# A change to a kernel

A Trainium2 kernel in Tile. Each change is traced through the code before it is run; then its result is given, and at the end why.

## The reference

~~~python
import math
import jax, jax.numpy as jnp
from jax import lax
import numpy as np
D_MODEL = 1024
BATCH = 1
SEQ = 2048
DEPTH = 1
MEM_LEN = 256
ATT_WIDTH = D_MODEL // 2
HEAD_DIM = 64
N_ATT_HEADS = ATT_WIDTH // HEAD_DIM
CONV_WIDTH = D_MODEL - ATT_WIDTH
CONV_K = 3
DILATED_PATTERNS = ((128, 1), (512, 4), (2048, 16))
N_MEM_HEADS = 4
MEM_HEAD_DIM = D_MODEL // N_MEM_HEADS
D_FF = 4 * D_MODEL
NORM_EPS = 1e-6
NEG_INF = -1e30
IN_COLS = 3 * ATT_WIDTH + 3 * CONV_WIDTH
kernel_name = "hybrid_dilated_attn_shortconv_block"
def rms_norm(x, g):
    xf = x.astype(jnp.float32)
    y = xf * lax.rsqrt(jnp.mean(xf * xf, axis=-1, keepdims=True) + NORM_EPS)
    return (y * g.astype(jnp.float32)).astype(x.dtype)
def dilated_window_attention(q, k, v, window, dilation):
    b, s, h, e = q.shape
    steps = window // dilation
    span = steps * dilation
    s_pad = -(-s // span) * span
    nb = s_pad // span
    pad = ((0, 0), (0, s_pad - s), (0, 0), (0, 0))
    def blocks(t):
        return jnp.pad(t, pad).reshape(b, nb, steps, dilation, h, e)
    def with_prev(t):
        prev = jnp.pad(t, ((0, 0), (1, 0), (0, 0), (0, 0), (0, 0), (0, 0)))[:, :-1]
        return jnp.concatenate([prev, t], axis=2)
    qb = blocks(q)
    kk = with_prev(blocks(k))
    vv = with_prev(blocks(v))
    scale = 1.0 / math.sqrt(e)
    scores = jnp.einsum('bnqrhe,bnkrhe->bnrhqk', qb, kk).astype(jnp.float32) * scale
    i = jnp.arange(steps)[:, None]
    j = jnp.arange(2 * steps)[None, :]
    band = (j >= i) & (j <= i + steps)
    has_prev = (jnp.arange(nb) > 0)[:, None, None]
    valid = band[None] & (has_prev | (j[None] >= steps))
    scores = jnp.where(valid[None, :, None, None], scores, NEG_INF)
    lse = jax.nn.logsumexp(scores, axis=-1)
    p = jnp.exp(scores - lse[..., None]).astype(v.dtype)
    o = jnp.einsum('bnrhqk,bnkrhe->bnqrhe', p, vv)
    o = o.reshape(b, s_pad, h, e)[:, :s]
    lse = jnp.transpose(lse, (0, 1, 4, 2, 3)).reshape(b, s_pad, h)[:, :s]
    return o, lse
def short_gated_conv(bg, cg, xc, conv_w):
    u = cg * xc
    up = jnp.pad(u, ((0, 0), (CONV_K - 1, 0), (0, 0)))
    s = u.shape[1]
    conv = sum(up[:, tap:tap + s] * conv_w[tap] for tap in range(CONV_K))
    return bg * conv
def hybrid_mixer(h, w_in, conv_w, g_attn_out, g_conv_out, w_out):
    b, s, _ = h.shape
    proj = h @ w_in
    q, k, v, bg, cg, xc = jnp.split(proj, 6, axis=-1)
    q = q.reshape(b, s, N_ATT_HEADS, HEAD_DIM)
    k = k.reshape(b, s, N_ATT_HEADS, HEAD_DIM)
    v = v.reshape(b, s, N_ATT_HEADS, HEAD_DIM)
    outs, lses = [], []
    for window, dilation in DILATED_PATTERNS:
        o, lse = dilated_window_attention(q, k, v, window, dilation)
        outs.append(o)
        lses.append(lse)
    mix_w = jax.nn.softmax(jnp.stack(lses, axis=0), axis=0)
    attn = jnp.einsum('pbsh,pbshe->bshe', mix_w, jnp.stack(outs, axis=0).astype(jnp.float32))
    attn = attn.astype(h.dtype).reshape(b, s, ATT_WIDTH)
    conv = short_gated_conv(bg, cg, xc, conv_w)
    merged = jnp.concatenate([rms_norm(attn, g_attn_out), rms_norm(conv, g_conv_out)], axis=-1)
    return merged @ w_out
def memory_cross_attention(h, mem_n, w_q_mem, w_kv_mem, w_o_mem):
    b, s, _ = h.shape
    q = (h @ w_q_mem).reshape(b, s, N_MEM_HEADS, MEM_HEAD_DIM)
    kv = mem_n @ w_kv_mem
    k, v = jnp.split(kv, 2, axis=-1)
    k = k.reshape(b, MEM_LEN, N_MEM_HEADS, MEM_HEAD_DIM)
    v = v.reshape(b, MEM_LEN, N_MEM_HEADS, MEM_HEAD_DIM)
    scores = jnp.einsum('bshe,bmhe->bhsm', q, k).astype(jnp.float32) / math.sqrt(MEM_HEAD_DIM)
    p = jax.nn.softmax(scores, axis=-1).astype(v.dtype)
    o = jnp.einsum('bhsm,bmhe->bshe', p, v).reshape(b, s, D_MODEL)
    return o @ w_o_mem
def squared_relu_mlp(h, w_up, w_down):
    a = jax.nn.relu(h @ w_up)
    return (a * a) @ w_down
def setup_inputs(seed: int = 0) -> dict:
    key = jax.random.key(seed)
    ks = jax.random.split(key, 17)
    f32 = jnp.float32
    def dense(k, fan_in, shape, gain=1.0):
        return jax.random.normal(k, shape, f32) * (gain * fan_in ** -0.5)
    def gain(k, n):
        return 1.0 + 0.02 * jax.random.normal(k, (n,), f32)
    return {
        "x": jax.random.normal(ks[0], (BATCH, SEQ, D_MODEL), f32),
        "mem": jax.random.normal(ks[1], (BATCH, MEM_LEN, D_MODEL), f32),
        "g_mix": gain(ks[2], D_MODEL),
        "w_in": dense(ks[3], D_MODEL, (D_MODEL, IN_COLS)),
        "conv_w": dense(ks[4], CONV_K, (CONV_K, CONV_WIDTH)),
        "g_attn_out": gain(ks[5], ATT_WIDTH),
        "g_conv_out": gain(ks[6], CONV_WIDTH),
        "w_out": dense(ks[7], D_MODEL, (D_MODEL, D_MODEL), 0.5),
        "g_xattn": gain(ks[8], D_MODEL),
        "g_mem": gain(ks[9], D_MODEL),
        "w_q_mem": dense(ks[10], D_MODEL, (D_MODEL, D_MODEL)),
        "w_kv_mem": dense(ks[11], D_MODEL, (D_MODEL, 2 * D_MODEL)),
        "w_o_mem": dense(ks[12], D_MODEL, (D_MODEL, D_MODEL), 0.5),
        "g_mlp": gain(ks[13], D_MODEL),
        "w_up": dense(ks[14], D_MODEL, (D_MODEL, D_FF)),
        "w_down": dense(ks[15], D_FF, (D_FF, D_MODEL), 0.5),
        "g_final": gain(ks[16], D_MODEL),
    }
def reference(x, mem, g_mix, w_in, conv_w, g_attn_out, g_conv_out, w_out,
              g_xattn, g_mem, w_q_mem, w_kv_mem, w_o_mem,
              g_mlp, w_up, w_down, g_final):
    for _ in range(DEPTH):
        x = x + hybrid_mixer(rms_norm(x, g_mix), w_in, conv_w, g_attn_out, g_conv_out, w_out)
        x = x + memory_cross_attention(rms_norm(x, g_xattn), rms_norm(mem, g_mem),
                                       w_q_mem, w_kv_mem, w_o_mem)
        x = x + squared_relu_mlp(rms_norm(x, g_mlp), w_up, w_down)
    return rms_norm(x, g_final)
_drawn_inputs = setup_inputs
def setup_inputs(seed=0):
    import zlib
    import numpy as np
    out = dict(_drawn_inputs(seed))
    spreads = {}
    factors = {'g_mix': 3.424,
     'g_attn_out': 8.0,
     'g_conv_out': 8.0,
     'g_xattn': 8.0,
     'g_mem': 8.0,
     'g_mlp': 4.941,
     'g_final': 2.866}
    for name, (base, spread) in spreads.items():
        noise = np.random.default_rng([zlib.crc32(name.encode()), seed]).standard_normal(out[name].shape)
        drawn = base * np.exp(spread * noise) if base else spread * noise
        out[name] = __import__('jax').numpy.asarray(drawn.astype(out[name].dtype))
    for name, factor in factors.items():
        out[name] = (out[name] * factor).astype(out[name].dtype)
    return out
~~~

## The kernel

This version passes the check below. Parts that the changes do not touch are left out, as marked.

~~~python
import concourse.bass as bass
from concourse import mybir
F32 = mybir.dt.float32
F32R = mybir.dt.float32r
AF = mybir.ActivationFunctionType
OP = mybir.AluOpType
AX = mybir.AxisListType
PSUM = bass.MemoryType.PSUM
T, D, FF, J = 2048, 1024, 4096, 256
KC = D // 128
NTB = T // 512
HT = 1024
EPS = 1e-6
NEG = -1e30
NPAGE, NW, NS = 20, 6, 10
def f(ap):
    return ap.bitcast(F32)
class Later:
    def __init__(self):
        self.t, self.n, self.todo = 0, 0, []
    def at(self, d, fn, *args):
        self.todo.append((self.t + d, self.n, fn, args))
        self.n += 1
    def tick(self):
        self.t += 1
        due = sorted(x for x in self.todo if x[0] <= self.t)
        self.todo = [x for x in self.todo if x[0] > self.t]
        for _, _, fn, args in due:
            fn(*args)
    def flush(self):
        while self.todo:
            self.tick()
def body(tc, a, out):
    with tc.manual_schedule():
        _body(tc, a, out)
def _body(tc, a, out):
    nc = tc.nc
    pe, dve, act, pool, sp = nc.tensor, nc.vector, nc.scalar, nc.gpsimd, nc.sync
    cp = tc.alloc_tile_pool(name="const", bufs=1)
    dp = tc.alloc_tile_pool(name="dram", bufs=1, space=bass.MemoryType.DRAM)
    mp = tc.alloc_tile_pool(name="main", bufs=1)
    pp = tc.alloc_tile_pool(name="psum", bufs=1, space=PSUM)
    lt = Later()
    later, tick = lt.at, lt.tick
    def page(shape, dt=F32):
        return mp.tile(shape, dt, name="pg", tag="pg", bufs=NPAGE)
    def w4(shape, dt=F32):
        return mp.tile(shape, dt, name="w4", tag="w4", bufs=NW)
    def s2(shape, dt=F32):
        return mp.tile(shape, dt, name="s2", tag="s2", bufs=NS)
    def bank(shape=(128, 512)):
        return pp.tile(list(shape), F32, name="ps", tag="ps", bufs=8)
    def const(name, shape):
        t = cp.tile(shape, F32, name=name)
        sp.dma_start(t, a[name])
        return t
    vd = dp.tile([3, T, 512], F32, name="vd")
    qkd = dp.tile([4, 4, 128, T], F32, name="qkd")
    bgd = dp.tile([NTB, 128, 4, 512], F32, name="bgd")
    ud = dp.tile([2, 128, 4, 512], F32, name="ud")
    cvd = dp.tile([4, 128, T], F32, name="cvd")
    atd = dp.tile([4, 128, T], F32, name="atd")
    x1d = dp.tile([KC, 128, T], F32, name="x1d")
    aqd = dp.tile([2, 2, 128, 4, 512], F32, name="aqd")
    wbd = dp.tile([2, 2, 128, 4, 512], F32, name="wbd")
    ptd = dp.tile([2, 2, 2, 128, 4, 512], F32, name="ptd")
    x2d = dp.tile([KC, 128, T], F32, name="x2d")
    memd = dp.tile([128, KC, J], F32, name="memd")
    mzd = dp.tile([4, 2, 3, 2, T], F32, name="mzd")
    btd = dp.tile([4, 3, 2, T], F32, name="btd")
    def split(hi, lo, src, eng=None):
        act.activation(hi, src, AF.Copy)
        (eng or dve).tensor_tensor(lo, src, f(hi), OP.subtract)
    def mm3(ps, items):
        n = len(items)
        for i, (wh, wl, xh, xl) in enumerate(items):
            pe.matmul(ps, wh, xh, start=i == 0, stop=False)
            pe.matmul(ps, wh, xl, start=False, stop=False)
            pe.matmul(ps, wl, xh, start=False, stop=i == n - 1)
    def rsqrt(dst, src, n, width):
        tmp = cp.tile([128, 32], F32, name="tmp", bufs=2)
        ms, s, r, t = (tmp[:, i * n:(i + 1) * n] for i in range(4))
        dve.tensor_scalar(ms, src, 1.0 / width, EPS, OP.mult, OP.add)
        act.activation(s, ms, AF.Sqrt)
        dve.reciprocal(r, s)
        dve.tensor_tensor(t, r, r, OP.mult)
        dve.tensor_tensor(t, t, ms, OP.mult)
        dve.tensor_scalar(t, t, -0.5, 1.5, OP.mult, OP.add)
        dve.tensor_tensor(dst, r, t, OP.mult)
    def rows(acc):
        st = bank()
        n = acc.shape[1] // 128
        for j in range(n):
            pe.matmul(st[:, j:j + 1], acc[:, j * 128:j * 128 + 128], ones, start=True, stop=True)
        return st[:, :n]
    def bcast(r):
        rb = bank()
        n = r.shape[1]
        for j in range(n):
            pe.transpose(rb[:, j * 128:j * 128 + 128], r[:, j:j + 1].to_broadcast([128, 128]), ident)
        return rb[:, :n * 128]
    def rvec():
        return cp.tile([128, 8], F32, name="rvec", bufs=4)
    def addsq(acc, c, eng=None):
        if acc is None:
            acc = s2([128, c.shape[1]])
            act.activation(acc, c, AF.Square)
            return acc
        sq = s2([128, c.shape[1]])
        act.activation(sq, c, AF.Square)
        (eng or pool).tensor_tensor(acc, acc, sq, OP.add)
        return acc
    class Weights:
        def __init__(self, srcs, deep):
            self.srcs, self.deep, self.raw, self.hl = srcs, deep, {}, {}
        def load(self, i):
            if i >= len(self.srcs) or i in self.raw:
                return
            i -= i % 2
            t = page([128, 2, KC, 128])
            for j in range(2):
                self.raw[i + j] = t[:, j]
                sp.dma_start(t[:, j], self.srcs[i + j].rearrange("p (k c) -> p k c", k=KC))
        def split(self, i):
            if i < len(self.srcs) and i not in self.hl:
                self.load(i)
                self.hl[i] = w4([128, KC, 128], F32R), w4([128, KC, 128], F32R)
                for j, e in enumerate((dve if i else pool, pool)):
                    split(*(t_[:, 4 * j:4 * j + 4] for t_ in (*self.hl[i], self.raw[i])), e)
        def get(self, i):
            for d in range(2 + self.deep):
                self.split(i + d)
            for d in range(2, 5):
                self.load(i + d)
            return self.hl[i]
    order = (1, 2, 6, 7, 4, 5, 3)
    QUAD = [(0, 0), (0, 1), (1, 0), (1, 1)]
    DST = {1: (0, 0), 2: (0, 0), 6: (0, 1), 7: (1, 1), 4: (1, 0), 5: (1, 1), 3: (0, 1)}
    DONE = (2, 4, 5, 3)
    KIND = ["ux", "qk"] * 2 + [None] * 2 + ["w", "w", "s", "s", "o", "o"] + ["up", "down"] * 8
    NS_ = len(KIND)
    KEEP = [kd in ("ux", "qk", "up") for kd in KIND]
    BQ = [{} for g in range(NS_)]
    WQ, WP, OP_, S2_, TS, C = {}, {}, {}, {}, {}, {}
    LOOK = 4
    bk, pss, OUT = {}, {}, {}
    WSUM = ({3: (-2, -1, 4, 5), 2: (-2, -1, 4, 5), 1: (14, 15, 16, 17), 4: (18, 19, 20, 21)},
            {3: (-2, -1, 2, 4), 2: (-2, 0, 3, 5), 1: (10, 13, 14, 17), 4: (18, 19, 20, 21)})
    OSUM = ({3: (0, 1, 2, 3), 2: (0, 1, 2, 3), 4: (6, 7, 8, 9), 1: (10, 11, 12, 13)},
# ... lines 150 to 165 left out
    def w_hi(n):
        g, r = divmod(n, 28)
        p, m = order[r // 4], r % 4
        src = S2_[m] if p in (6, 3) else WQ[g, *{1: (0, 0), 2: (0, 1), 7: (0, 0), 4: (1, 1), 5: (1, 0)}[p]][:, m]
        WP[n] = t_ = w4([128, 2, 4, 128], F32R)
        hi, lo = (t_[:, l].rearrange("p k c -> p (k c)") for l in range(2))
        act.activation(hi, src, AF.Copy)
        WP["lo", n] = lo, src, hi
    def w_lo(n, eng):
        lo, src, hi = WP.pop(("lo", n))
        eng.tensor_tensor(lo, src, f(hi), OP.subtract)
    def w_sum(g, i, m):
        a11, a12, a21, a22 = (WQ[g, i_, j][:, m] for i_, j in QUAD)
        if i == 3:
            dve.tensor_tensor(a11, a11, a21, OP.subtract)
        if i == 2:
            S2_[m] = s2([128, 512])
            dve.tensor_tensor(S2_[m], a22, a11, OP.subtract)
        if i == 1:
            dve.tensor_tensor(a21, a21, a22, OP.add)
        if i == 4:
            dve.tensor_tensor(S2_[m], a12, S2_[m], OP.subtract)
    def o_sum(g, i, k):
        b11, b12, b21, b22 = (BQ[g][q][:, k] for q in QUAD)
        if KEEP[g]:
            x, y, op = {3: (b12, b11, OP.subtract), 4: (b21, b12, OP.subtract), 1: (b22, b12, OP.subtract)}[i]
            to = TS[g, i, k] = s2([128, 512])
        else:
            x, y, op, to = {3: (b22, b12, OP.subtract, b12), 2: (b11, b12, OP.add, b11),
                            4: (b21, b11, OP.subtract, b21), 1: (b22, b11, OP.subtract, b11)}[i]
        dve.tensor_tensor(to, x, y, op)
# ... lines 197 to 210 left out
    def o_lo(o, k, eng):
        lo, src, hi = OP_.pop(("lo", o, k))
        eng.tensor_tensor(lo, src, f(hi), OP.subtract)
    plan, post = {}, {}
    def put(n, *job):
        plan.setdefault(n, []).append(job)
    def after(n, *job):
        post.setdefault(n, []).append(job)
    def w_eng(n):
        g = n // 28
        return dve if n % 4 == 1 and (KIND[g] in ("ux", "up", "down") and g != 19 or g == 10) else pool
    steps = [n for n in range(NS_ * 28) if KIND[n // 28]]
    W0 = 6 * 28
    for n in steps:
        put(W0 + (-2, -1, 0, 0)[n - W0] if W0 <= n < W0 + 4 else n - LOOK, w_hi, n)
        if n % 4 == 0:
            for k in range(4):
                put(n - 4 + k // 2, o_hi, n // 4, k)
    for n in steps:
        put(W0 + (-1, 0, 0, 1)[n - W0] if W0 <= n < W0 + 4 else n - LOOK + 1, w_lo, n, w_eng(n))
        if n % 4 == 0:
            for k in range(4):
                put(n - 3 + k // 2, o_lo, n // 4, k, dve)
    for g in range(NS_):
        if KIND[g]:
            for fn, tab in ((w_sum, WSUM[KEEP[g]]), (o_sum, OSUM[KEEP[g]])):
                for i, ds in tab.items():
                    for m, d in enumerate(ds):
                        if g == 6 and i in (2, 3):
                            d = (1, 2, 4, 5)[m] if fn is w_sum else (3, 3, 4, 4)[m]
                        put(28 * g + d, fn, g, i, m)
        if KIND[g] and g + 1 < NS_ and KIND[g + 1]:
            for d, q in ((13, (0, 0)), (19, (1, 1)), (21, (1, 0)), (22, (0, 1))):
                after(28 * g + d, w_load, g + 1, *q)
    def ahead(n):
        for fn, *args in plan.pop(n, ()):
            fn(*args)
    def behind(n):
        for fn, *args in post.pop(n, ()):
            fn(*args)
    def done(n):
        g, r = divmod(n, 28)
        OUT[KIND[g]](g, order[r // 4], r % 4, pss.pop(n))
    def step(n, prev=True):
        if prev:
            done(n - 1)
        ahead(n)
        pss[n] = mlp_mm(n)
        behind(n)
        tick()
    def mlp_mm(n, cols=slice(0, 512), mid=None):
        r = n % 28
        p, m = order[r // 4], r % 4
        if cols.start == 0:
            if p in (1, 2, 5):
                bk[p, m] = bank()
        ps = bk[{6: 1, 7: 1, 4: 1, 3: 5}.get(p, p), m][:, cols]
        wt, o = WP[n], OP_[n // 4]
        for k in range(4):
            for j, (l, x) in enumerate(((0, 0), (0, 1), (1, 0))):
                pe.matmul(ps, wt[:, l, k], o[x][:, k, cols], start=k == 0 and j == 0 and p in (1, 2, 5),
                          stop=k == 3 and j == 2, skip_group_check=True)
            if mid and k == 1:
                mid()
        return ps
    def half(hf, j):
        return slice(hf * HT + j * 512, hf * HT + j * 512 + 512)
    acc_ = {}
    def square(key, y, eng):
        sq = s2([128, 512])
        act.activation(sq, y, AF.Square)
        if key not in acc_:
            acc_[key] = sq
        else:
            later(1, eng.tensor_tensor, acc_[key], acc_[key], sq, OP.add)
    def dma(dst, src):
        sp.dma_start(dst, src)
    xt, XU, XH = {}, {}, [{}, {}]
    BQ[0] = BQ[1] = XH[0]
    BQ[2] = BQ[3] = XH[1]
    rx, rbx, accx = {}, {}, {}
    def ld_x(n):
        if n < 8:
            xt[n] = [w4([128, 4, 256]) for _ in range(2)]
            if n:
                for i in range(2):
                    sp.dma_start(xt[n][i], a["xT"][:, 4 * i:4 * i + 4, n * 256:n * 256 + 256])
    ld_x(0)
    wvr = [page([128, 4, 512]) for i in range(2)]
    g_mix = cp.tile([128, KC], F32, name="g_mix")
    for i in range(4):
        js = slice(2 * i % 4, 2 * i % 4 + 2)
        sp.dma_start(xt[0][i // 2][:, js], a["xT"][:, 2 * i:2 * i + 2, :256])
        if i == 0:
            sp.dma_start(g_mix, a["g_mix"])
        sp.dma_start(wvr[i // 2][:, js], a["w_v"][:, 2 * i:2 * i + 2])
    ones = cp.tile([128, 1], F32, name="ones")
    dve.memset(ones, 1.0)
    dummy = cp.tile([128, 1], F32, name="dummy")
    act.activation(dummy, ones, AF.Sqrt)
    ld_x(1)
    ident = const("ident", [128, 128])
    wbr = [page([128, 2, KC, 128]) for i in range(2)]
    for i in range(4):
        sp.dma_start(wbr[i // 2][:, i % 2], a["w_in"][16 + i].rearrange("p (k c) -> p k c", k=KC))
    ld_x(2)
    g_ac = const("g_ac", [128, KC])
    g_x = const("g_xattn", [128, KC])
    g_mem = const("g_mem", [128, KC])
    g_mlp = const("g_mlp", [128, KC])
    g_fin = const("g_final", [128, KC])
    cw = const("conv_w", [128, 4, 3])
    r1 = cp.tile([128, 16], F32, name="r1")
    r1s = cp.tile([128, 16], F32, name="r1s")
    ss2 = cp.tile([128, 16], F32, name="ss2")
    rc = cp.tile([128, 16], F32, name="rc")
    wv = [[page([128, 4, 512], F32R) for l in range(2)] for i in range(2)]
    wb = []
    def xk(n, k):
        return xt[n][k // 4][:, k % 4]
    def stat_sq(n, i):
        sq = s2([128, 2, 256])
        act.activation(sq, xt[n][i // 2][:, 2 * (i % 2):2 * (i % 2) + 2], AF.Square)
        accx[n, i] = sq
        if i:
            dve.tensor_tensor(accx[n, 0], accx[n, 0], sq, OP.add)
        if i == 3:
            accx[n] = accx[n, 0][:, 0]
            dve.tensor_tensor(accx[n], accx[n], accx[n, 0][:, 1], OP.add)
    def stat_mm(n):
        st = rows(accx[n])
        rx[n] = cp.tile([128, 2], F32, name="rx", bufs=4)
        rsqrt(rx[n], st, 2, D)
    def stat_rb(n):
        rbx[n] = s2([128, 256])
        act.activation(rbx[n], bcast(rx[n]), AF.Copy)
    def raw_split(n, k):
        if k == 0:
            XU[n] = [page([128, KC, 256], F32R) for l in range(2)]
        hi, lo = (XU[n][l][:, k] for l in range(2))
        g = g_mix[:, k:k + 1]
        act.activation(hi, xk(n, k), AF.Copy, scale=g)
        dve.scalar_tensor_tensor(lo, xk(n, k), g, f(hi), op0=OP.mult, op1=OP.subtract)
    def scale_k(n, k):
        q = k // 4, n // 2 % 2
        if q not in XH[n // 4]:
            XH[n // 4][q] = page([128, 4, 512])
        dve.scalar_tensor_tensor(XH[n // 4][q][:, k % 4, n % 2 * 256:n % 2 * 256 + 256], xk(n, k), g_mix[:, k:k + 1], rbx[n],
                                 op0=OP.mult, op1=OP.mult)
    def raw_v(n, k, pss):
        wh, wl = (wv[k // 4][l][:, k % 4] for l in range(2))
        for j in range(2):
            xh, xl = (XU[n][l][:, k, j * 128:j * 128 + 128] for l in range(2))
            for i, (st_, mv) in enumerate(((xh, wh), (xh, wl), (xl, wh))):
                pe.matmul(pss[j], st_, mv, start=k == 0 and i == 0, stop=k == KC - 1 and i == 2)
    def store_v(b, vs):
        a_, rr = divmod(b, 4)
        sp.dma_start(vd[2, b * 128:b * 128 + 128, :], vs)
        sp.dma_start(vd[1].rearrange("(n rr a u) c -> rr a n u c", n=4, rr=4, a=4)[rr, a_], vs)
        sp.dma_start(vd[0].rearrange("(n r u) c -> r n u c", n=16, r=16)[b], vs)
    def v_outs(n, pss):
        for j in range(2):
            vs = s2([128, 512])
            act.activation(vs, pss[j], AF.Copy, scale=rx[n][:, j:j + 1])
            later(1, store_v, 2 * n + j, vs)
    def gate(n, m, fn=None):
        if m % 2 == 0:
            bk["g"] = bank()
        ps = bk["g"][:, m % 2 * 256:m % 2 * 256 + 256]
        mm3(ps, [(wb[m][:, 0, k], wb[m][:, 1, k], XU[n][0][:, k], XU[n][1][:, k]) for k in range(KC)])
        if m % 2:
            to = s2([128, 2, 256])
            for i in range(2):
                dve.tensor_tensor(to[:, i], bk["g"][:, i * 256:i * 256 + 256], rbx[n], OP.mult)
            later(1, dma, bgd[n // 2, :, m - 1:m + 1, n % 2 * 256:n % 2 * 256 + 256], to)
        tick()
    def h_sum(hf, k):
        b11, b12, b21, b22 = (XH[hf][q][:, k] for q in QUAD)
        dve.tensor_tensor(b12, b22, b12, OP.subtract)
        dve.tensor_tensor(b12, b11, b12, OP.add)
    def ahead_x(n):
        if n < 8:
            for k in range(KC):
                raw_split(n, k)
                if k % 2:
                    stat_sq(n, k // 2)
    def finish_x(n):
        for k in range(KC):
            scale_k(n, k)
        ld_x(n + 3)
    pss0 = [[bank(), bank()] for i in range(2)]
    for k in range(KC):
        raw_split(0, k)
        split(wv[k // 4][0][:, k % 4], wv[k // 4][1][:, k % 4], wvr[k // 4][:, k % 4], pool)
        raw_v(0, k, pss0[0])
        if k % 2:
            stat_sq(0, k // 2)
    ahead_x(1)
    for k in range(KC):
        if k % 2 == 0:
            t_ = page([128, 2, KC, 128], F32R)
            wb.append(t_)
            split(t_[:, 0], t_[:, 1], wbr[k // 4][:, k // 2 % 2], pool)
        raw_v(1, k, pss0[1])
        if k == 1:
            stat_mm(0)
        if k == 4:
            stat_rb(0)
            v_outs(0, pss0[0])
            stat_mm(1)
    finish_x(0)
    stat_rb(1)
    tick()
    for m in range(4):
        gate(0, m)
        if m == 0:
            v_outs(1, pss0[1])
            finish_x(1)
    ahead_x(2)
    for m in range(4):
        gate(1, m)
    for n in range(2, 8):
        ps = [bank(), bank()]
        for k in range(KC):
            raw_v(n, k, ps)
            if k == 1:
                stat_mm(n)
            if k == 4:
                stat_rb(n)
        v_outs(n, ps)
        if n == 7:
            w_load(0, 0, 0)
            w_load(0, 1, 0)
            w_load(0, 1, 1)
            w_load(0, 0, 1)
        finish_x(n)
        tick()
        for m in range(4):
            if n == 7:
                ahead(m - 4)
            gate(n, m)
            if m == 0:
                ahead_x(n + 1)
        if n == 4:
            for k in range(4):
                later(1 + k, h_sum, 0, k)
    U, BG, CY = {}, {}, {}
    def ux_out(g, p, m, ps):
        hf = g // 2
        i, j = DST[p]
        if i == 0 or j:
            if (g, i, j) not in C:
                C[g, i, j] = page([128, 4, 512])
            c = C[g, i, j][:, m]
        if p in (1, 6, 7):
            act.activation(c, ps, AF.Copy)
        elif p == 4:
            c = C[g, 0, 0][:, m]
            dve.tensor_tensor(c, ps, c, OP.mult)
        else:
            dve.tensor_tensor(c, ps, c, OP.add)
            if p == 3:
                dve.tensor_tensor(c, c, C[g, 1, 1][:, m], OP.mult)
        if p in (4, 3) and m == 3:
            U[hf, j] = C[g, 0, j]
            if hf == 0:
                later(1, dma, ud[j], U[hf, j])
    def qk_split(g, i, j, m, src):
        if m % 2 == 0:
            bk["k"] = page([128, 2, 2, 512], F32R)
        t_ = bk["k"][:, m % 2]
        act.activation(t_[:, 0], src, AF.Copy)
        later(1, dve.tensor_tensor, t_[:, 1], src, f(t_[:, 0]), OP.subtract)
        for l in range(2):
            later(1 + l, dma, qkd[m, 2 * i + l, :, half(g // 2, j)], f(t_[:, l]))
    def qk_out(g, p, m, ps):
        i, j = DST[p]
        if p == 4:
            qk_split(g, i, j, m, ps)
            return
        if (g, i, j) not in C:
            C[g, i, j] = page([128, 4, 512])
        c = C[g, i, j][:, m]
        if p in (1, 6, 7):
# ... lines 495 to 499 left out
    def u_load(j):
        U[0, j] = page([128, 4, 512])
        sp.dma_start(U[0, j], ud[j])
    def bg_load(hf, j):
        BG[hf, j] = page([128, 4, 512])
        sp.dma_start(BG[hf, j], bgd[2 * hf + j])
    def u_edge():
        U["e"] = [None] * 4
        for c in range(4):
            if c % 2 == 0:
                t_ = s2([128, 2, 2, 128])
                dve.memset(t_[:, :, :, 0:1], 0.0)
            dve.tensor_copy(t_[:, c % 2, :, 1:128], U[1, 1][:, c].rearrange("p (r u) -> p r u", u=128)[:, 2:4, 0:127])
            U["e"][c] = t_[:, c % 2].rearrange("p r u -> p (r u)")
    def conv(hf, j, c):
        tb = 2 * hf + j
# ... lines 516 to 518 left out
        before = U[(tb - 1) // 2, (tb - 1) % 2][:, c] if tb else U["e"][c]
        act.activation(y, u, AF.Copy, scale=cw[:, c, 2:3])
        for i in (1, 0):
            later(2 - i, conv_tap, y, u, before[:, before.shape[1] - 256 + 128 * i:], cw[:, c, i:i + 1])
        later(2, (pool if hf == j else dve).tensor_tensor, y, y, BG[hf, j][:, c], OP.mult)
        later(3, square, ("c", tb), y, pool)
        if c == 3:
            later(3, dma, cvd[:, :, half(hf, j)].rearrange("c p t -> p c t"), CY[tb])
            later(6, conv_rows, tb)
    def conv_tap(y, u, before, w):
        n = before.shape[1]
        dve.scalar_tensor_tensor(y[:, n:], u[:, :512 - n], w, y[:, n:], op0=OP.mult, op1=OP.add)
        dve.scalar_tensor_tensor(y[:, :n], before, w, y[:, :n], op0=OP.mult, op1=OP.add)
    def conv_rows(tb):
        rsqrt(rc[:, tb * 4:tb * 4 + 4], rows(acc_["c", tb]), 4, 512)
# ... lines 534 to 543 left out
    def mem_load(src):
        mem["x"] = page([128, KC, J])
        sp.dma_start(mem["x"], src)
    def mk(k):
        return mem["x"][:, k]
    def mem_sum(k):
        mem["acc"] = addsq(mem.get("acc"), mk(k), dve)
    def mem_rows():
        st = rows(mem["acc"])
        mem["r"] = rvec()
        rsqrt(mem["r"][:, :2], st, 2, D)
    def mem_scale(k):
        if k == 0:
            mem["rb"] = bcast(mem["r"][:, :2])
        dve.scalar_tensor_tensor(mk(k), mk(k), g_mem[:, k:k + 1], mem["rb"], op0=OP.mult, op1=OP.mult)
        if k == 7:
            later(2, dma, memd, mem["x"])
    def mem_pages():
        mem["hl"] = [page([128, KC, J], F32R) for l in range(2)]
    def mem_split(k):
        split(mem["hl"][0][:, k], mem["hl"][1][:, k], mk(k), pool)
    WS2 = Weights([a["w_kv"][i] for i in range(8)] + [a["w_qT"][i] for i in range(8)], True)
    for n, fn, *args in ((32, mem_load, a["memT"]), (40, mem_rows), (94, mem_load, memd), (98, mem_pages),
                         (98, WS2.load, 0), (106, WS2.load, 2), (109, WS2.load, 4), (108, WS2.split, 0), (110, WS2.split, 1)):
        after(n, fn, *args)
    for k in range(KC):
# ... lines 570 to 575 left out
    K, QT, VT = {}, {}, {}
    def load_q(pr):
        for h in range(2):
            QT[pr, 2, h] = t_ = page([128, T], F32R)
            for l in range(2):
                sp.dma_start(f(t_[l * 64:l * 64 + 64]), qkd[pr, l, h * 64:h * 64 + 64])
    def order_q(pr, pat, b):
# ... lines 583 to 586 left out
        if pat:
            to = to.rearrange("p (n rr a u) -> p a rr n u", n=4, rr=4, a=4)[:, b]
            pool.tensor_copy(to, src.rearrange("p (rr n u) -> p rr n u", rr=4, n=4))
        else:
            to = to.rearrange("p (n b r u) -> p b r n u", n=16, b=4, r=4)[:, b]
# ... lines 592 to 596 left out
    def load_k(pr, h, i):
        K[pr, h, i] = t_ = page([128, T], F32R)
        src = qkd[pr, 2 + i, h * 64:h * 64 + 64]
        sp.dma_start(f(t_[0:64]), src)
        if pr:
            sp.dma_start(f(t_[64:128]), src)
    def dup_k(h, i):
        dve.tensor_copy(K[0, h, i][64:128], f(K[0, h, i][0:64]))
    def load_v(pr, pat):
        VT[pr, pat] = t_ = page([128, 16, 128])
        sp.dma_start(t_, vd[pat].rearrange("(b q) c -> q b c", q=128)[:, :, pr * 128:pr * 128 + 128])
# ... lines 608 to 612 left out
    QO = (0, 2, 4, 6, 8, 9, 11, 13)
    def halves(t_, pat):
        if pat == 1:
            return t_.rearrange("p (a h u) -> p h a u", a=4, h=2)
        return t_.rearrange("p (r h u) -> p h r u", r=16, h=2)
    def first(pat, b):
        return pat == 2 or (pat == 1 and b < 4) or (pat == 0 and b == 0)
    def qk(i):
        pr, pat, b = units[i]
        if pat == 2 and b == 0:
            stat[pr] = cp.tile([128, 2, 96], F32, name="stat", bufs=2)
# ... lines 624 to 634 left out
        S = bank()
        Sm = s2([128, 512])
        P = s2([128, 512])
# ... lines 638 to 640 left out
        for h in range(2):
# ... lines 642 to 650 left out
            else:
                n0 = max(b - 1, 0) * 8
                kv = [t_.rearrange("p (r u) -> p r u", r=16)[:, :, n0:n0 + 16] for t_ in kt]
            pe.matmul(Sh, qv, kv[0], start=True, stop=False)
            pe.matmul(Sh, qv, kv[1], start=False, stop=True)
        for h in range(2):
            Sh = S[:, h * 256:h * 256 + 256]
# ... lines 658 to 678 left out
    def kblocks(i):
        pr, pat, b = units[i]
        if first(pat, b):
            return [(0, b)]
        return [(0, b - 4 if pat == 1 else b - 1), (1, b)]
    def tr(i):
        kbs = kblocks(i)
        pt = bank()
        t_ = s2([128, 2, 2, 128])
        for j, (half, _) in enumerate(kbs):
            for h in range(2):
                pe.transpose(pt[:, j * 256 + h * 128:j * 256 + h * 128 + 128],
                             PR[i][:, h * 256 + half * 128:h * 256 + half * 128 + 128], ident)
        w = 256 * len(kbs)
        dve.tensor_copy(t_.rearrange("p i h q -> p (i h q)")[:, :w], pt[:, :w])
        PTT[i] = t_
    def pv(i):
        pr, pat, b = units[i]
# ... lines 697 to 701 left out
        nps = NPS[0]
        V = VT[pr, pat]
        for j, (_, kb) in enumerate(kbs):
            for h in range(2):
                pe.matmul(nps[h * 64:h * 64 + 64, b % 4], V[:, kb, h * 64:h * 64 + 64], PTT[i][:, j, h],
                          start=j == 0, stop=j == len(kbs) - 1, skip_group_check=True)
        if b % 4 == 3:
            g = b // 4
            Np = NT[pr, pat]
            if pat == 2:
                act.activation(Np[:, g * 512:g * 512 + 512], nps.rearrange("p b q -> p (b q)"), AF.Copy)
            elif pat == 1:
                dst = Np.rearrange("p (a rr u) -> p rr a u", a=4, rr=4)[:, :, :, g * 32:g * 32 + 32]
                act.activation(dst, nps.rearrange("p rr (a u) -> p rr a u", a=4), AF.Copy)
            else:
                dst = Np.rearrange("p (r n u) -> p n r u", r=16, n=16)[:, g * 4:g * 4 + 4]
                act.activation(dst, nps.rearrange("p n (r u) -> p n r u", r=16), AF.Copy)
    cb = {}
    def comb_t(pr):
        cb["s"] = ts_ = w4([128, 2, 128])
        for i in range(2):
            tp = bank()[:96, :128]
            pe.transpose(tp, stat[pr][:, i], ident)
            dve.tensor_copy(ts_[:96, i], tp)
    def comb_st(pr):
        ts_ = cb["s"]
        for i in range(2):
            d = mzd[pr, i]
            for h in range(2):
                sp.dma_start(d[0, h].rearrange("(r b u) -> b r u", r=16, b=16), ts_[h * 16:h * 16 + 16, i])
                sp.dma_start(d[1, h].rearrange("(a b u) -> b a u", a=4, b=16), ts_[32 + h * 16:48 + h * 16, i])
            sp.dma_start(d[2].rearrange("h (b q) -> (h b) q", b=16), ts_[64:96, i])
    def comb_ld(pr):
        cb["w"] = w4([128, 14, 32])
        for i in range(2):
            sp.dma_start(cb["w"][:, i * 3:i * 3 + 3],
                         mzd[pr, i].rearrange("p h t -> p (h t)").rearrange("p (g c) -> g p c", c=32))
    def comb_w(pr, part, eng):
        w = cb["w"]
        M, e, ez = w[:, 12], w[:, 6:9], w[:, 9:12]
        if part == 0:
            dve.tensor_tensor(M, w[:, 0], w[:, 1], OP.min)
            dve.tensor_tensor(M, M, w[:, 2], OP.min)
            for i in range(3):
                eng.tensor_tensor(e[:, i], M, w[:, i], OP.subtract)
        if part == 1:
            act.activation(e, e, AF.Exp)
            eng.tensor_tensor(ez, e, w[:, 3:6], OP.mult)
            eng.tensor_tensor(M, ez[:, 0], ez[:, 1], OP.add)
            eng.tensor_tensor(M, M, ez[:, 2], OP.add)
        if part == 2:
            dve.reciprocal(M, M)
            for i in range(3):
                eng.tensor_tensor(e[:, i], e[:, i], M, OP.mult)
    def comb_bt(pr):
        sp.dma_start(btd[pr].rearrange("p h t -> p (h t)").rearrange("p (g c) -> g p c", c=32), cb["w"][:, 6:9])
    def comb_tb(pr, tb, eng, bts):
        ts = slice(tb * 512, tb * 512 + 512)
        N = [NT[pr, i] for i in range(3)]
        n = 0
        for i in range(3):
            for x, y, op in ((N[i], bts[i], OP.mult), (N[0], N[i][:, ts], OP.add))[:2 if i else 1]:
                x = x[:, ts]
                if pr == 3:
                    later(n if tb else n // 2, eng.tensor_tensor, x, x, y, op)
                else:
                    eng.tensor_tensor(x, x, y, op)
                n += 1
    def comb_ldb(pr, tb, eng, d1, d2):
        ts = slice(tb * 512, tb * 512 + 512)
        b01 = w4([128, 2, 512])
        b2 = (s2 if pr == 3 else w4)([128, 512])
        bts = [b01[:, 0], b01[:, 1], b2]
        for h in range(2):
            hs = slice(h * 64, h * 64 + 64)
            sp.dma_start(b01[hs], btd[pr, 0:2, h, ts].unsqueeze(0).to_broadcast([64, 2, 512]))
            sp.dma_start(b2[hs], btd[pr, 2, h:h + 1, ts].to_broadcast([64, 512]))
        later(d1, comb_tb, pr, tb, eng, bts)
        if pr < 3 or tb > 1:
            later(d2, dma, atd[pr, :, ts], NT[pr, 0][:, ts])
    def combine(pr):
        last = pr == 3
        eng = dve if last else pool
        for d, fn in zip((1, 1, 4) if last else (1, 2, 4), (comb_t, comb_st, comb_ld)):
            later(d, fn, pr)
        for i in range(3):
            later((4, 5, 5)[i] if last else 8 + 2 * i, comb_w, pr, i, eng)
        later(6 if last else 14, comb_bt, pr)
        for tb in range(NTB):
            if last:
                later((6, 7, 10, 14)[tb], comb_ldb, pr, tb, dve if tb < 2 else pool, 3, 10)
            else:
                later(15 + 5 * tb, comb_ldb, pr, tb, pool, 2, 8)
    yb = {}
    def y_load(i, tb):
        yb[i, tb] = d = {"y": page([128, 4, 512])}
        n = 4 if i or tb > 1 else 3
        ts = slice(tb * 512, tb * 512 + 512)
        sp.dma_start(d["y"][:, :n], (atd, cvd)[i][:n, :, ts].rearrange("k p t -> p k t"))
        d["k"] = [d["y"][:, k] for k in range(n)]
        if n == 3:
            d["k"].append(NT[3, 0][:, ts])
        if i:
            d["r"] = rc[:, tb * 4:tb * 4 + 4]
    def y_sum(i, tb):
        d = yb[i, tb]
        acc = None
        for k in range(4):
            acc = addsq(acc, d["k"][k], dve)
        d["acc"] = acc
    def y_rows(i, tb):
        d = yb[i, tb]
        st = rows(d["acc"])
        d["r"] = rvec()[:, :4]
        rsqrt(d["r"], st, 4, 512)
    def y_rb(i, tb):
        d = yb[i, tb]
        d["rb"] = bcast(d["r"])
    def y_k(i, tb, k):
        d = yb[i, tb]
        dve.scalar_tensor_tensor(d["y"][:, k], d["k"][k], g_ac[:, 4 * i + k:4 * i + k + 1], d["rb"],
                                 op0=OP.mult, op1=OP.mult)
    def y_scale(i, tb, t0, step=0):
        later(t0, y_rb, i, tb)
        for k in range(4):
            later(t0 + step * k, y_k, i, tb, k)
    A = {}
    K5 = [page([128, KC, J], F32R) for l in range(2)]
    def fold_q(t):
        h, e = divmod(t, 2)
        if e == 0:
            bk["f"] = [bank() for i in range(4)]
        if h % 2 == 0 and e == 1:
            for i in range(2):
                A[i, h // 2] = page([128, 4, 512])
        wh, wl = WS2.get(8 + t)
        kh, kl = K5[0][:, t], K5[1][:, t]
        for fc in range(KC):
            ps = bk["f"][fc // 2][:, fc % 2 * J:fc % 2 * J + J]
            for j, (st_, mv) in enumerate(((wh, kh), (wh, kl), (wl, kh))):
                pe.matmul(ps, st_[:, fc], mv, start=e == 0 and j == 0 and fc % 2 == 0, stop=e == 1 and j == 2,
                          skip_group_check=True)
            if e and fc % 2:
                for i in range(2):
                    fk = fc - 1 + i
                    to = A[fk // 4, h // 2][:, fk % 4, h % 2 * J:h % 2 * J + J]
                    src, g = bk["f"][fc // 2][:, i * J:i * J + J], g_x[:, fk:fk + 1]
                    if fc % 4 == 1:
                        act.activation(to, src, AF.Copy, scale=g)
                    else:
                        dve.tensor_scalar(to, src, g, None, OP.mult)
        if e and h % 2:
            for i in range(2):
                later(1 if h == 1 else 14 + 4 * i, dma, aqd[i, h // 2], A[i, h // 2])
    def mem_proj(t, w, KV, eng):
        ps = bank()[:, :J]
        mm3(ps, [(w[0][:, k], w[1][:, k], mem["hl"][0][:, k], mem["hl"][1][:, k]) for k in range(KC)])
        split(KV[0][:, t], KV[1][:, t], ps, eng)
    for j in range(16):
        if j < 8:
            mem_proj(j, WS2.get(j), K5, dve)
        else:
            if j == 15:
                act.activation(dummy, ones, AF.Exp)
                qk(0)
                qk(1)
            fold_q(j - 8)
        behind(4 * 28 + j)
        if j == 4:
            load_q(0)
        if j == 10:
            load_v(0, 2)
        if j in (6, 7, 8, 9):
            load_k(0, (j - 6) // 2, (j - 6) % 2)
        if j in (10, 11, 12, 13):
            dup_k((j - 10) // 2, (j - 10) % 2)
        tick()
    WS = Weights([a["w_kv"][i] for i in range(8, 16)] + [a["w_o"][i] for i in range(8)], True)
    for i in range(len(units) + 4):
        if i % 2 == 0:
            for fn, d in ((qk, 0), (tr, 2), (pv, 4)):
                for u in (i - d, i - d + 1):
                    if (2 if fn is qk else 0) <= u < len(units):
                        fn(u)
                        if fn is pv and units[u][1:] == (0, 15):
                            combine(units[u][0])
        if i == 192 - 38:
            later(18, WS.load, 0)
            later(20, mem_load, memd)
            later(22, WS.load, 2)
            later(24, y_load, 1, 0)
            later(26, y_load, 1, 1)
            later(30, mem_pages)
            for k in range(KC):
                later(31 + k // 2, mem_split, k)
            later(36, WS.split, 0)
            later(41, w_load, 6, 0, 0)
            later(42, w_load, 6, 0, 1)
            later(42, WS.load, 4)
            later(43, WS.load, 6)
        tick()
    R = {}
    def r_load(g, i, j):
        R[g, i, j] = page([128, 4, 512])
        ts = half(g % 2, j)
        sp.dma_start(R[g, i, j], a["xT"][:, 4 * i:4 * i + 4, ts] if g < 8 else
                     x1d[4 * i:4 * i + 4, :, ts].rearrange("k p t -> p k t"))
    def x1_rows(tb, acc):
        st = rows(acc)
        rsqrt(r1[:, tb * 4:tb * 4 + 4], st, 4, D)
        dve.tensor_scalar(r1s[:, tb * 4:tb * 4 + 4], r1[:, tb * 4:tb * 4 + 4], -1.0 / 16, None, OP.mult)
        dve.tensor_scalar(r1[:, tb * 4:tb * 4 + 4], r1[:, tb * 4:tb * 4 + 4], 1.0 / 16, None, OP.mult)
    def x2_rows(tb, acc):
        st = rows(acc)
        dve.tensor_copy(ss2[:, tb * 4:tb * 4 + 4], st)
    def res_out(g, p, m, ps):
        t = g % 2
        i, j = DST[p]
        y = R[g, i, j][:, m]
        dve.tensor_tensor(y, ps, y, OP.add)
        if p in DONE:
            square((g, j), y, pool)
            if m == 3:
                later(1, dma, (x1d if g < 8 else x2d)[4 * i:4 * i + 4, :, half(t, j)].rearrange("k p t -> p k t"), R[g, i, j])
            if (p, m) in ((4, 3), (3, 3)):
                later(2, x1_rows if g < 8 else x2_rows, 2 * t + j, acc_[g, j])
    PT = {}
    def b_load(g, i, j):
        BQ[g][i, j] = page([128, 4, 512])
        sp.dma_start(BQ[g][i, j], aqd[i, j] if g < 10 else ptd[g - 10, i, j])
    def soft_out(g, p, m, ps):
        i, j = DST[p]
        if (g, i, j) not in C:
            C[g, i, j] = page([128, 4, 512])
        P = C[g, i, j][:, m]
        if p in (1, 6, 7):
            act.activation(P, ps, AF.Copy)
            return
        c = g % 2 * 8 + i * 4 + m
        sm = cp.tile([128, 8], F32, name="small", bufs=6)
        P2, ps2 = (t_.rearrange("p (h j) -> p h j", h=2) for t_ in (P, ps))
        if p == 4:
            dve.tensor_reduce(sm[:, 0:2], ps2, op=OP.max, axis=AX.X)
        else:
            for h in range(2):
                dve.tensor_tensor_reduce(P2[:, h], ps2[:, h], P2[:, h], 1.0, -3e38, OP.add, OP.max, sm[:, h:h + 1])
        dve.tensor_scalar(sm[:, 2:4], sm[:, 0:2], r1s[:, c:c + 1], None, OP.mult)
        for h in range(2):
            act.activation(P2[:, h], (ps2 if p == 4 else P2)[:, h], AF.Exp, bias=sm[:, 2 + h:3 + h], scale=r1[:, c:c + 1],
                           accum_out=sm[:, 4 + h:5 + h])
        later(1, soft_norm, P2, sm)
        later(2, soft_t, g, i, j, m, P)
    def soft_norm(P2, sm):
        dve.reciprocal(sm[:, 6:8], sm[:, 4:6])
        for h in range(2):
            dve.tensor_scalar(P2[:, h], P2[:, h], sm[:, 6 + h:7 + h], None, OP.mult)
    def soft_t(g, i, j, m, P):
        pt = bank((128, 4, 128))
        for k in range(4):
            pe.transpose(pt[:, k], P[:, k * 128:k * 128 + 128], ident)
        if m == 0:
            PT[g, j, i] = page([128, 4, 512])
        act.activation(PT[g, j, i][:, :, m * 128:m * 128 + 128], pt, AF.Copy)
        if m == 3:
            later(1, dma, ptd[g - 8, j, i], PT[g, j, i])
    X, Y = [{}, {}], {}
    ssr = {}
    FIN = 14
    def x_load(hf, i, j):
        X[hf][i, j] = page([128, 4, 512])
        sp.dma_start(X[hf][i, j], x2d[4 * i:4 * i + 4, :, half(hf, j)].rearrange("k p t -> p k t"))
    def x_rs(hf):
        ssr[hf] = rvec()
        rsqrt(ssr[hf], ss2[:, hf * 8:hf * 8 + 8], 8, D)
    def x_rb(hf, j):
        ssr["rb", hf, j] = bcast(ssr[hf][:, j * 4:j * 4 + 4])
    def x_scale(hf, j, k):
        x = X[hf][k // 4, j][:, k % 4]
        dve.scalar_tensor_tensor(x, x, g_mlp[:, k:k + 1], ssr["rb", hf, j], op0=OP.mult, op1=OP.mult)
    def x_sum(hf, k):
        b11, b12, b21, b22 = (X[hf][i, j][:, k] for i, j in QUAD)
        dve.tensor_tensor(b12, b22, b12, OP.subtract)
        dve.tensor_tensor(b12, b11, b12, OP.add)
    def y_in(hf, i, j):
        Y[hf, i, j] = page([128, 4, 512])
        sp.dma_start(Y[hf, i, j], x2d[4 * i:4 * i + 4, :, half(hf, j)].rearrange("k p t -> p k t"))
# ... lines 988 to 1001 left out
    def fin_rows(hf, j):
        st = rows(acc_["y", hf, j])
        ssr["f", hf, j] = rvec()
        rsqrt(ssr["f", hf, j][:, :4], st, 4, D)
    def fin_rb(hf, j):
        ssr["fb", hf, j] = bcast(ssr["f", hf, j][:, :4])
    def fin_m(hf, j, k):
        y = Y[hf, k // 4, j][:, k % 4]
        dve.scalar_tensor_tensor(y, y, g_fin[:, k:k + 1], ssr["fb", hf, j], op0=OP.mult, op1=OP.mult)
        if k % 4 == 3:
            sp.dma_start(out[k - 3:k + 1, :, half(hf, j)].rearrange("k p t -> p k t"), Y[hf, k // 4, j])
    def final(hf, j):
        later(1, fin_rows, hf, j)
        d = 2 if hf else FIN
        later(d, fin_rb, hf, j)
        for k in range(KC):
            later(d + 1 + (k // 2 if hf else k), fin_m, hf, j, k)
    def down_out(g, p, m, ps):
        q, hf = (g - 12) // 2 % 4, (g - 12) // 8
        i, j = DST[p]
        y = Y[hf, i, j][:, m]
        dve.tensor_tensor(y, ps, y, OP.add)
        if q == 3 and p in DONE:
            square(("y", hf, j), y, dve if hf and j and p == 3 else pool)
            if (p, m) in ((4, 3), (3, 3)):
                later(1, final, hf, j)
            if hf == 1 and j == 1:
                act.activation(y, y, AF.Copy, scale=g_fin[:, 4 * i + m:4 * i + m + 1])
# ... lines 1030 to 1033 left out
    def y_put(i, tb):
        BQ[6 + tb // 2][1 - i, tb % 2] = yb[i, tb]["y"]
    for i, tb, d in ((1, 2, 8), (1, 3, 10), (0, 2, 12), (0, 3, 13)):
# ... lines 1037 to 1048 left out
    XLD = {(0, 0): 4, (1, 0): 6, (1, 1): 12, (0, 1): 13}
    XSC = {(0, 0): (9, 11, 13, 15), (1, 0): (20, 21, 22, 23), (1, 1): (21, 22, 23, 24), (0, 1): (27, 28, 29, 30)}
# ... lines 1051 to 1067 left out
    B = {}
    V5 = [page([128, KC, J], F32R) for l in range(2)]
    def fold_o(t):
# ... lines 1071 to 1078 left out
        for jb in range(2):
            jl = slice(jb * 128, jb * 128 + 128)
            for nh in range(2):
                ns = slice(nh * 4, nh * 4 + 4)
                ps = bk["f"][jb][nh]
                for j, (st_, mv) in enumerate(((vh, wh), (vh, wl), (vl, wh))):
# ... lines 1085 to 1127 left out
    def last_mm(h, mid=None):
        cs = slice(h * 256, h * 256 + 256)
        y = Y[1, 0, 1][:, 3, cs]
        dve.tensor_tensor(y, mlp_mm(n, cs, mid), y, OP.add)
        act.activation(sq[h], y, AF.Square)
    def last_rows(h):
        st = bk["st"]
        for j in range(2):
            c = 2 * h + j
            pe.matmul(st[:, c:c + 1], acc_["y", 1, 1][:, c * 128:c * 128 + 128], ones, start=True, stop=False)
            pe.matmul(st[:, c:c + 1], sq[h][:, j * 128:j * 128 + 128], ones, start=False, stop=True)
        rsqrt(rv[h][:, :2], st[:, 2 * h:2 * h + 2], 2, D)
    def last_rb(h):
        rbp[h] = bcast(rv[h][:, :2])
        act.activation(rbs[h], rbp[h], AF.Copy)
    def last_out(h, *work):
        cs = slice(h * 256, h * 256 + 256)
        hs = slice(HT + 512 + h * 256, HT + 768 + h * 256)
        for (i, j), eng in work:
            for m in (2 * j, 2 * j + 1):
                y = Y[1, i, 1][:, m, cs]
                if (i, m) == (0, 3):
                    dve.scalar_tensor_tensor(y, y, g_fin[:, 3:4], rbp[h], op0=OP.mult, op1=OP.mult)
                else:
                    eng.tensor_tensor(y, y, rbs[h] if eng is pool else rbp[h], OP.mult)
            k = 4 * i + 2 * j
            sp.dma_start(out[k:k + 2, :, hs].rearrange("k p t -> p k t"), Y[1, i, 1][:, 2 * j:2 * j + 2, cs])
    last_mm(0)
    last_mm(1, lambda: last_rows(0))
    last_rb(0)
    last_out(0, ((0, 0), dve), ((1, 0), pool))
    last_rows(1)
    last_rb(1)
    last_out(0, ((0, 1), dve), ((1, 1), pool))
    last_out(1, ((0, 0), dve), ((1, 1), pool), ((0, 1), dve), ((1, 0), dve))
    lt.flush()
    pp.release()
# ... lines 1165 to 1167 left out
def _layouts(inp):
# ... lines 1169 to 1173 left out
    def feat(m):
        return np.ascontiguousarray(m.reshape(-1, 128, m.shape[1]).transpose(1, 0, 2))
    def mtiles(w):
        k, m = w.shape
        return np.ascontiguousarray(w.reshape(k // 128, 128, m // 128, 128).transpose(2, 1, 0, 3)
                                    .reshape(m // 128, 128, k))
    def col(g):
        return np.ascontiguousarray(g.reshape(-1, 128).T)
    o["xT"] = feat(n["x"][0].T[:, perm])
    o["memT"] = feat(n["mem"][0].T)
    w = n["w_in"]
    t = mtiles(w)
    o["w_in"] = np.ascontiguousarray(t[[*range(16, 24), *range(8), *range(12, 16)]])
    o["w_v"] = feat(w[:, 1024:1536])
    o["w_out"] = mtiles(n["w_out"])
    o["w_kv"] = mtiles(n["w_kv_mem"])
# ... lines 1190 to 1194 left out
    o["g_ac"] = col(np.concatenate([n["g_attn_out"], n["g_conv_out"]]))
    for g in ("g_mix", "g_xattn", "g_mem", "g_mlp", "g_final"):
        o[g] = col(n[g])
    o["ident"] = np.eye(128, dtype=np.float32)
    def mask(qi, ki, kb, cur):
        ok = ((kb == cur - 1) & (ki >= qi)) | ((kb == cur) & (ki <= qi))
        return np.where(ok, np.float32(0), np.float32(NEG)).astype(np.float32)
# ... lines 1202 to 1214 left out
def kernel(**inputs):
# ... lines 1216 to 1219 left out
    arrays, perm = _layouts(inputs)
    nc = bacc.Bacc("TRN2", target_bir_lowering=False, num_devices=1)
    aps = {n: nc.dram_tensor(n, v.shape, mybir.dt.from_np(v.dtype), kind="ExternalInput").ap()
           for n, v in arrays.items()}
    out = nc.dram_tensor("out_0_dram", (KC, 128, T), F32, kind="ExternalOutput").ap()
# ... lines 1225 to 1232 left out
~~~

## The check

Each version is built for the chip and then run in the instruction-level simulator with its race detector on. The run must end, and the outputs must be finite and agree with the reference within bounds. A version can fail by a data race, a semaphore race, a deadlock, NaN or inf, wrong values, a read of memory that it has not written, or a refusal by the build. The simulator fills memory that was never written with NaN and refuses most reads of bytes that still belong to an earlier tile. Tile gives a tile its slot at its first write; tiles of one tag take their slots in the order in which the code first writes them, while other ready work may be reordered; a deadlock over slots is found when the kernel is built.

## Change 1, to the kernel above

~~~diff
--- before.py
+++ after.py
@@ -298,12 +298,14 @@
     ld_x(0)
     wvr = [page([128, 4, 512]) for i in range(2)]
     g_mix = cp.tile([128, KC], F32, name="g_mix")
-    for i in range(4):
-        js = slice(2 * i % 4, 2 * i % 4 + 2)
-        sp.dma_start(xt[0][i // 2][:, js], a["xT"][:, 2 * i:2 * i + 2, :256])
+    for i, n in ((0, 1), (1, 1), (2, 2), (4, 2), (6, 2)):
+        js, ks = slice(i % 4, i % 4 + n), slice(i, i + n)
+        if False:
+            sp.dma_start(g_mix, a["g_mix"])
+        sp.dma_start(xt[0][i // 4][:, js], a["xT"][:, ks, :256])
         if i == 0:
             sp.dma_start(g_mix, a["g_mix"])
-        sp.dma_start(wvr[i // 2][:, js], a["w_v"][:, 2 * i:2 * i + 2])
+        sp.dma_start(wvr[i // 4][:, js], a["w_v"][:, ks])
     ones = cp.tile([128, 1], F32, name="ones")
     dve.memset(ones, 1.0)
     dummy = cp.tile([128, 1], F32, name="dummy")
@@ -401,7 +403,7 @@
     pss0 = [[bank(), bank()] for i in range(2)]
     for k in range(KC):
         raw_split(0, k)
-        split(wv[k // 4][0][:, k % 4], wv[k // 4][1][:, k % 4], wvr[k // 4][:, k % 4], pool)
+        split(wv[k // 4][0][:, k % 4], wv[k // 4][1][:, k % 4], wvr[k // 4][:, k % 4], dve if k < 2 else pool)
         raw_v(0, k, pss0[0])
         if k % 2:
             stat_sq(0, k // 2)
@@ -789,7 +791,7 @@
         later(6 if last else 14, comb_bt, pr)
         for tb in range(NTB):
             if last:
-                later((6, 7, 10, 14)[tb], comb_ldb, pr, tb, dve if tb < 2 else pool, 3, 10)
+                later((6, 8, 11, 15)[tb], comb_ldb, pr, tb, dve if tb < 2 else pool, 3, 10)
             else:
                 later(15 + 5 * tb, comb_ldb, pr, tb, pool, 2, 8)
     yb = {}
@@ -885,7 +887,7 @@
                         fn(u)
                         if fn is pv and units[u][1:] == (0, 15):
                             combine(units[u][0])
-        if i == 192 - 38:
+        if i == 192 - 40:
             later(18, WS.load, 0)
             later(20, mem_load, memd)
             later(22, WS.load, 2)
~~~

### Trace

1. The diff in order.
   - (a) The start-up loads of `xt[0]` and `wvr` go from four equal pieces to five, `(i, n)` in (0,1), (1,1), (2,2), (4,2), (6,2). The `g_mix` load stays under `i == 0`, with a dead `if False` copy.
   - (b) The weight split of `wv` for k = 0, 1 moves its subtract from `pool` to `dve`.
   - (c) The last pair's `comb_ldb` delays go from 6, 7, 10, 14 to 6, 8, 11, 15. This touches tags `w4`, `s2` and `pg`, plus `btd` and `atd`.
   - (d) The block of `later` calls starts at i = 152 instead of 154. This touches tag `pg` and the first two `w4` tiles of `WS`.

2. Does (a) cover every slice?
   - (0,1): tile 0, js 0:1, ks 0:1. (1,1): tile 0, js 1:2, ks 1:2. (2,2): tile 0, js 2:4, ks 2:4.
   - (4,2): tile 1, js 0:2, ks 4:6. (6,2): tile 1, js 2:4, ks 6:8.
   - All eight chunks of both inputs land once, and the lengths match. `xk` reads `xt[n][k // 4][:, k % 4]`, the same mapping. `g_mix` is written before `raw_split(0, 0)` in code.
   - The loop now binds `n` in `_body`, and `last_mm` reads a free `n`. `for n in range(2, 8)` rebinds it later, so the 2 left here does not survive.

3. Is (b) legal? `(eng or dve).tensor_tensor(lo, src, f(hi), OP.subtract)` has only SBUF operands from partition 0, the same form `dve` already runs by default. Tile tracks `wv` and `wvr`. The values are the same fp32 subtraction, so the arithmetic is unchanged.

4. Tick arithmetic for (d). There are 192 units, and the tick at the end of iteration i is number i + 1. From i = 152 the ticks are:
   - `WS.load(0)` 170, `mem_load` 172, `WS.load(2)` 174, the two `y_load` 176 and 178.
   - `mem_pages` 182, splits 183 to 186, `WS.split(0)` 188.
   - `w_load` 193 and 194, `WS.load(4)` 194, `WS.load(6)` 195. Before, each was two later.

5. Could an earlier page load sit on the in-order SP queue, waiting for a slot that only a later SP DMA lets go?
   - The suspect is pair 2's combine. `pv(143)` runs at i = 146, so `comb_ldb(2, 3)` runs at tick 146 + 30 = 176 and `NT[2, *]` is still needed. `WS.load(2)` now comes at 174, before that DMA; it used to share tick 176 and come after it.
   - Pages at tick 174, counted high: `K[3]` 4, `NT[2]` 3, `NT[3]` for patterns 2 and 1 2, raw `QT[3,2]` 2, `QT[3,1]` 2, `QT[3,0]` 2, `VT` 2. That is 17. With `WS` 0, `mem["x"]` and `WS` 2 it is 20, equal to `NPAGE`. Nothing needs `NT[2]` back.
   - The placing of `order_q` and of the NT allocation is left out, so this is an upper estimate from the printed uses.

6. The next request is `y_load(1, 0)` at 176. `comb_ldb(2, 3)` has the same tick but was registered at i = 146, so `sorted` by (time, n) puts it first. `qk(175)` was also issued by i = 174, so `QT[3,1]` frees.
   - At 182 the count is `K` 4, `NT[2,0]` 1, `NT[3]` 3, `QT` 2, `VT` 1, `WS` 2, mem 1, y 2 = 16, plus 2 = 18.
   - At 193 the last `qk` pair, issued at i = 190, has given back K and QT. The page side of (d) has room.

7. Data order for (d). `cvd` and `memd` were stored during the projection phases: `mem_scale` writes `memd`, and the memory load already happens once after it at step 94. No source read by the moved loads is produced between i = 152 and 154.

8. Now (c). Call combine's time 0; it runs at i = 194. Ticks 1 and 2 end i = 194 and 195, ticks 3 to 18 end j = 0 to 15 of the fold loop, and tick 19 ends step 168, if the left-out loop ticks once per j as its twin does.
   - `comb_tb` runs at d + 3. A `later(0)` or `later(1)` made inside a tick fires at the next one, so `b01` is last read at d + 4.
   - Its life is now 6–10, 8–12, 11–15, 15–19, where it was 6–10, 7–11, 10–14, 14–18. At most two overlap, as with tb 2 and 3 at tick 15, where `comb_ldb` has the lower n.

9. Is two `b01` enough room in `w4`, with `NW` = 6? `WS.get(j)` splits up to j + 2. The PE can finish item j without the new pair, which leaves pair j + 1, the new pair and two extras: 2 + 2 + 2 = 6. `cb["w"]` ends with `comb_bt` at tick 6, queued ahead of the first `comb_ldb`. It fits.

10. The tail is the tight one: the last `b01` now lives through tick 19, the end of step 168.
   - `w_hi` is planned at 166, 167, 168, 168 for tiles 168 to 171, and tile 172 at 168. At step 168 that is 5 W tiles plus `b01` = 6, exactly `NW`.
   - At j = 14: `WS` 14 and 15 are 4, plus `b01`, plus W168 = 6. At j = 15: 2 + 1 + 2 = 5. At step 169, tile 173 takes the slot of 168, whose matmuls are already issued, and `b01` has been read. No cycle arises.

11. `b2` is in `s2`. Its last read is n = 3, at tick 18 + 3 = 21, step 170. By then `w_sum` has made two of the four `S2_` tiles; ten slots leave margin over those, `b2` and a few squares.

12. Is the attention value finished before it is read?
   - For tb = 1 the last add now runs at tick 11 + 4 = 15, end of j = 12, instead of j = 11. `y_load` takes `NT[3, 0]` directly for tb < 2, so `y_sum(0, 1)` must be issued later than that. Its call is in left-out lines.
   - The printed consumer is `o_sum` 3 of g = 6 at steps 3 and 4, which leaves several ticks for sum, rows and scale.
   - For tb = 2 and 3 the `atd` stores come at 21 and 25. The tb = 3 add ends at 22, before its store. The loads listed with d = 12 and 13 fit only group 6 steps (ticks about 31, 32), since in the fold loop they would precede even the old stores.

13. Weighing. Every printed access is whole and ordered, and both slot totals that reach their limit, 20 pages and 6 `w4`, do not exceed it. The riskiest new access is the tb = 3 `b01`, held into step 168, closed by the plan `(-2, -1, 0, 0)` giving five W tiles beside it. What remains is the unseen `y_sum(0, 1)` call and unseen page loads near tick 25; a fault there would be wrong values or a slot deadlock. The forecast is a pass.

Verdict before the run: it passes the check (chance of passing: 80 in 100).

### Result

The version passed the check.

## Why change 1 passed

A near version produced NaN or inf:

~~~text
NonfiniteError: btd_81 has 65536 nan elements, 100%
~~~

From that version to this one:

~~~diff
--- before.py
+++ after.py
@@ -299,10 +299,12 @@
     wvr = [page([128, 4, 512]) for i in range(2)]
     g_mix = cp.tile([128, KC], F32, name="g_mix")
-    for i in range(4):
-        js = slice(2 * i % 4, 2 * i % 4 + 2)
-        sp.dma_start(xt[0][i // 2][:, js], a["xT"][:, 2 * i:2 * i + 2, :256])
+    for i, n in ((0, 1), (1, 1), (2, 2), (4, 2), (6, 2)):
+        js, ks = slice(i % 4, i % 4 + n), slice(i, i + n)
+        if False:
+            sp.dma_start(g_mix, a["g_mix"])
+        sp.dma_start(xt[0][i // 4][:, js], a["xT"][:, ks, :256])
         if i == 0:
             sp.dma_start(g_mix, a["g_mix"])
-        sp.dma_start(wvr[i // 2][:, js], a["w_v"][:, 2 * i:2 * i + 2])
+        sp.dma_start(wvr[i // 4][:, js], a["w_v"][:, ks])
     ones = cp.tile([128, 1], F32, name="ones")
     dve.memset(ones, 1.0)
@@ -402,5 +404,5 @@
     for k in range(KC):
         raw_split(0, k)
-        split(wv[k // 4][0][:, k % 4], wv[k // 4][1][:, k % 4], wvr[k // 4][:, k % 4], pool)
+        split(wv[k // 4][0][:, k % 4], wv[k // 4][1][:, k % 4], wvr[k // 4][:, k % 4], dve if k < 2 else pool)
         raw_v(0, k, pss0[0])
         if k % 2:
@@ -790,5 +792,5 @@
         for tb in range(NTB):
             if last:
-                later((5, 7, 10, 14)[tb], comb_ldb, pr, tb, dve if tb < 2 else pool, 3, 10)
+                later((6, 8, 11, 15)[tb], comb_ldb, pr, tb, dve if tb < 2 else pool, 3, 10)
             else:
                 later(15 + 5 * tb, comb_ldb, pr, tb, pool, 2, 8)
~~~

The easiest break is the tb = 0 delay in the tuple `(6, 8, 11, 15)[tb]`. `comb_ldb` reads `btd[pr, 0:2, h, ts]`, and `comb_bt` is the printed writer of that data.

For the last pair, `later(6 if last else 14, comb_bt, pr)` is registered before the loop over `tb`. `tick` runs due jobs from `sorted(...)` by time, then by registration number `n`. With 6 and 6, `comb_bt` is issued first, and Tile then orders the read behind the write. `comb_w` comes at 4, 5, 5, so the weights are finished too. The later loads, at 8, 11 and 15, come after it.

The near version has 5: the first `comb_ldb` is issued a tick before `comb_bt`, so no earlier write exists for the load to depend on. The simulator fills unwritten memory with NaN, and the message names `btd_81`, 100% NaN. Its 65536 elements match one `[64, 2, 512]` broadcast read, likely the first `b01` load.

The rule comes from the code (`Later`) and the stated NaN fill. The start-up loads still cover chunks 0 to 7 once, and the `dve` subtract is the same operation on tracked SBUF tiles. The passing kernel before the change had 6 as well.

On a chip such a load would fetch stale DRAM (not run).

The trace in hindsight. The forecast was right. Step 9 holds the deciding order, "`comb_bt` at tick 6, queued ahead of the first `comb_ldb`", but uses it only for `w4` room. No step asks who writes `btd` before the load, and step 13 names the tb = 3 `b01` slot as riskiest instead.

Recounted: ticks 170 to 195, lives 6–10, 8–12, 11–15, 15–19, pages 17, 20 and 18, six `w4` tiles. 

The pass settles for the simulator the doubts over `y_sum(0, 1)` and page loads near tick 25. Steps 5, 8, 10 and 12 leaned on left-out lines for page placement, the loop's ticks and `ahead` calls, and the loads into `y`.

To carry over. When a change moves delays in a deferred-job queue, compare each DRAM reader's tick with its writer's; at equal ticks, check which job was registered first.
